# A change to a kernel

A Trainium2 kernel in raw Bass. Each change is traced through the code before it is run; then its result is given, and at the end why.

## The inputs

From the reference program:

~~~python
D_MODEL = 1024
BATCH = 1
SEQ = 1024
DEPTH = 1
HEAD_DIM = 64
CONV_WIDTH = D_MODEL // 2
CONV_K = 3
N_Q_HEADS = (D_MODEL // 2) // HEAD_DIM
N_KV_HEADS = 2
Q_PER_KV = N_Q_HEADS // N_KV_HEADS
ATTN_WIDTH = N_Q_HEADS * HEAD_DIM
KV_WIDTH = N_KV_HEADS * HEAD_DIM
MIX_WIDTH = CONV_WIDTH + ATTN_WIDTH
IN_WIDTH = 3 * CONV_WIDTH + ATTN_WIDTH + 2 * KV_WIDTH
WINDOW = 128
BLOCK = 128
N_BUCKETS = 32
MAX_DISTANCE = 128
N_EXPERTS = 32
TOP_K = 4
D_FF = D_MODEL
SWIGLU_LIMIT = 7.0
SWIGLU_ALPHA = 1.702
MOE_BLOCK = 128
EPS = 1e-5
kernel_name = "hymba_conv_swa_sink_t5_moe_block"
_drawn_inputs = setup_inputs
def setup_inputs(seed: int = 0) -> dict:
    key = jax.random.key(seed)
    ks = jax.random.split(key, 20)
    f32 = jnp.float32
    nrm = lambda k, shape, s: jax.random.normal(k, shape, f32) * s
    return {
        "x": nrm(ks[0], (BATCH, SEQ, D_MODEL), 1.0),
        "norm_mix": 1.0 + nrm(ks[1], (DEPTH, D_MODEL), 0.02),
        "w_in": nrm(ks[2], (DEPTH, D_MODEL, IN_WIDTH), D_MODEL ** -0.5),
        "b_in": nrm(ks[3], (DEPTH, IN_WIDTH), 0.02),
        "conv_w": nrm(ks[4], (DEPTH, CONV_K, CONV_WIDTH), CONV_K ** -0.5),
        "q_norm": 1.0 + nrm(ks[5], (DEPTH, HEAD_DIM), 0.02),
        "k_norm": 1.0 + nrm(ks[6], (DEPTH, HEAD_DIM), 0.02),
        "sinks": nrm(ks[7], (DEPTH, N_Q_HEADS), 1.0),
        "rel_bias": nrm(ks[8], (N_BUCKETS, N_Q_HEADS), 0.1),
        "out_norm_conv": 1.0 + nrm(ks[9], (DEPTH, CONV_WIDTH), 0.02),
        "out_norm_attn": 1.0 + nrm(ks[10], (DEPTH, ATTN_WIDTH), 0.02),
        "w_out": nrm(ks[11], (DEPTH, MIX_WIDTH, D_MODEL), MIX_WIDTH ** -0.5),
        "b_out": nrm(ks[12], (DEPTH, D_MODEL), 0.02),
        "norm_ffn": 1.0 + nrm(ks[13], (DEPTH, D_MODEL), 0.02),
        "w_router": nrm(ks[14], (DEPTH, D_MODEL, N_EXPERTS), D_MODEL ** -0.5),
        "b_router": nrm(ks[15], (DEPTH, N_EXPERTS), 0.01),
        "w1": nrm(ks[16], (DEPTH, N_EXPERTS, D_MODEL, 2 * D_FF), D_MODEL ** -0.5),
        "b1": nrm(ks[17], (DEPTH, N_EXPERTS, 2 * D_FF), 0.02),
        "w2": nrm(ks[18], (DEPTH, N_EXPERTS, D_FF, D_MODEL), D_FF ** -0.5),
        "b2": nrm(ks[19], (DEPTH, N_EXPERTS, D_MODEL), 0.02),
    }
def setup_inputs(seed=0):
    import zlib
    import numpy as np
    out = dict(_drawn_inputs(seed))
    spreads = {}
    factors = {'sinks': 5.325, 'b1': 6.852, 'b2': 7.921}
    for name, (base, spread) in spreads.items():
        noise = np.random.default_rng([zlib.crc32(name.encode()), seed]).standard_normal(out[name].shape)
        drawn = base * np.exp(spread * noise) if base else spread * noise
        out[name] = __import__('jax').numpy.asarray(drawn.astype(out[name].dtype))
    for name, factor in factors.items():
        out[name] = (out[name] * factor).astype(out[name].dtype)
    return out
~~~

## The kernel

This version passes the check below. Parts that the changes do not touch are left out, as marked.

~~~python
from contextlib import ExitStack
import numpy as np
import concourse.bass as bass
from concourse import mybir
ALU = mybir.AluOpType
ACT = mybir.ActivationFunctionType
F32 = mybir.dt.float32
BF16 = mybir.dt.bfloat16
I32 = mybir.dt.int32
U32 = mybir.dt.uint32
AX_X = mybir.AxisListType.X
P = 128
D = 1024
S = 1024
NB = S // P
KD = D // P
CW = 512
CC = CW // P
HD = 64
NH = 8
HALF = NH // 2
NKV = 2
AW = NH * HD
KVW = NKV * HD
QKV0 = 3 * CW
IN_W = 3 * CW + AW + 2 * KVW
NBUCKET = 32
MAX_DISTANCE = 128
NE = 32
TOP_K = 4
LIMIT = 7.0
ALPHA = 1.702
EPS = 1e-5
MASKED = -1e30
CAP = 256
SIZE_STEP = 8
SIZES = tuple(range(P, 209, SIZE_STEP)) + (CAP,)
PIECES = 12
P1 = 8
LOADS = PIECES // 2
PW = 256
REL_W = 384
C_ID, C_TRI, C_IOTA, C_ONES, C_E, C_PART, C_TOK, C_HOT = 0, 128, 256, 512, 640, 672, 673, 689
C_MASK = C_HOT + REL_W
C_FLIP = C_MASK + REL_W
C_W = C_FLIP + P
def constants():
    c = np.zeros((P, C_W), np.float32)
    p = np.arange(P)
    c[:, C_ID:C_ID + P] = np.eye(P)
    c[:, C_TRI:C_TRI + P] = p[:, None] < p[None, :]
    c[:, C_IOTA:C_IOTA + CAP] = np.arange(CAP)
    c[:, C_ONES:C_ONES + P] = 1.0
    c[:, C_E:C_E + NE] = np.arange(NE)
    c[:, C_PART] = p
    tok = p[:, None] + P * np.arange(NB)[None, :]
    c[:, C_TOK:C_TOK + NB] = tok // 32
    c[:, C_TOK + NB:C_TOK + 2 * NB] = tok % 32
    half = NBUCKET // 2
    rel = 255 - np.arange(REL_W)
    n = np.maximum(rel, 1).astype(np.float32)
    large = half + (np.log(n / half) / np.log(MAX_DISTANCE / half) * (NBUCKET - half)).astype(np.int32)
# ... lines 63 to 68 left out
    def __init__(self, sem, unit=1, credit=0):
        self.sem, self.unit, self.credit = sem, unit, credit
    def of(self, t):
        n = t + (1 + self.credit)
        return n if self.unit == 1 else n * self.unit
class Steps:
    def __init__(self, sem, per):
        self.sem, self.per, self.n = sem, per, 0
    def did(self, ins):
        ins.then_inc(self.sem, 1)
        self.n += 1
    def value(self, t):
        return t * self.per + self.n
# ... lines 82 to 85 left out
def head_of(s):
    return HALF * (s // HALF) + 2 * (s % 2) + s % HALF // 2
def mixer(nc, x_rows, out_rows, h2_rows, rel_rows, norm_mix, w_in, b_in, conv_w, q_norm, k_norm, sinks,
          rel_bias, out_norm_conv, out_norm_attn, w_out, b_out, norm_ffn, w_router, b_router, const,
          cst, picked, gates, before):
    ident = cst[:, C_ID:C_ID + P]
    with ExitStack() as ctx:
        def sb(name, shape, dt=F32):
            return ctx.enter_context(nc.sbuf_tensor(name, shape, dt))
        def ps(name, shape):
            return ctx.enter_context(nc.psum_tensor(name, shape, F32))
        all_sems = []
        def sem(name):
            all_sems.append(ctx.enter_context(nc.semaphore(name)))
            return all_sems[-1]
        credited = []
        def event(name, unit=1, credit=0):
            e = Event(sem(name), unit, credit)
            if credit:
                credited.append(e)
            return e
# ... lines 107 to 162 left out
        def cols(n):
            used[0] += n
            return small[:, used[0] - n:used[0]]
# ... lines 166 to 202 left out
        x_turned = [event("x_turned_a"), event("x_turned_b")]
# ... lines 204 to 281 left out
        def wait(eng, e, t):
            eng.wait_ge(e.sem, e.of(t))
        @block.sync
        def _(sp):
            w_rows = w_in[0].rearrange("(k p) n -> p k n", p=P)
            sp.dma_start(x_in[:], x_rows[0:P, :]).then_inc(x_loaded.sem, 16)
            for dst, src in early:
                sp.dma_start(dst, src).then_inc(early_loaded, 16)
            for i in range(2):
                part = slice(i * KD // 2, (i + 1) * KD // 2)
                sp.dma_start(w_in_sb[:, part, QKV0:IN_W], w_rows[:, part, QKV0:IN_W]).then_inc(qkv_w_loaded[i], 16)
            sp.dma_start(b_qkv_row[:], b_in[0, QKV0:IN_W].partition_broadcast(P)).then_inc(qkv_b_loaded, 16)
            sp.wait_ge(rel_made, 1)
            sp.dma_start(rel_rows, rel_row).then_inc(rel_stored, 16)
            def load_conv_w(c):
                for j in range(3):
                    first = j * CW + c * P
                    sp.dma_start(w_in_sb[:, :, first:first + P], w_rows[:, :, first:first + P]).then_inc(conv_w_loaded[c], 16)
            load_conv_w(0)
            sp.wait_ge(rel_stored, 16)
            slanted = bass.AP(tensor=rel_rows.tensor, offset=0, ap=[[1, P], [REL_W, NH], [1, 2 * P]])
            sp.dma_start(probs[:], slanted).then_inc(bias_loaded, 16)
            for c in range(1, CC):
                load_conv_w(c)
            for dst, src in late:
                sp.dma_start(dst, src).then_inc(late_loaded, 16)
            sp.dma_start(w_out_sb[:], w_out[0].rearrange("(k p) n -> p k n", p=P)).then_inc(out_w_loaded, 16)
            def load_block(n, rows):
                wait(sp, x_normed, n)
                sp.dma_start(x_in[:], rows).then_inc(x_loaded.sem, 16)
            def load_residual(t):
                wait(sp, x1_ready, t - 1)
                sp.dma_start(x_res[:], x_rows[bass.ds(t * P, P), :]).then_inc(res_loaded.sem, 16)
            with sp.Fori(0, NB - 1) as t:
                load_block(t, x_rows[bass.ds((t + 1) * P, P), :])
                load_residual(t)
            load_residual(NB - 1)
# ... lines 319 to 440 left out
            def mean(ss, ms, width):
                return nc.vector.tensor_scalar(ms, ss, 1.0 / width, EPS, ALU.mult, ALU.add)
# ... lines 443 to 496 left out
            def then_wait(t, ins):
                vstep.did(ins)
                dve.wait_ge(vstep.sem, vstep.value(t))
# ... lines 500 to 632 left out
            def turn_x(n, i):
                for k in range(4 * i, 4 * i + 4):
                    last = pe.transpose(ps_c[:, i, (k % 4) * P:(k % 4 + 1) * P], xn[:, k * P:(k + 1) * P], ident)
                last.then_inc(x_turned[i].sem, 1)
# ... lines 637 to 766 left out
                one_block(t, True)
            one_block(NB - 1, False)
def experts(nc, h2_rows, out_rows, w1, b1, w2, b2, cst, picked, gates, before):
    ident = cst[:, C_ID:C_ID + P]
    ones = cst[:, C_ONES:C_ONES + P]
    last_size = len(SIZES) - 1
    second_rows = ((SIZES.index(144), 16), (SIZES.index(192), 64), (last_size, P))
    with ExitStack() as ctx:
        def sb(name, shape, dt=F32):
            return ctx.enter_context(nc.sbuf_tensor(name, shape, dt))
        def ps(name, shape):
            return ctx.enter_context(nc.psum_tensor(name, shape, F32))
        def sem(name):
            return ctx.enter_context(nc.semaphore(name))
        credited = []
        def event(name, unit=1, credit=0):
            e = Event(sem(name), unit, credit)
            if credit:
                credited.append(e)
            return e
        def wait(eng, e, t):
            eng.wait_ge(e.sem, e.of(t))
        w_slot = sb("w_slot", [P, LOADS, KD, 2 * PW])
        b1T = sb("b1T", [P, 2 * P1, NE])
        b2T = sb("b2T", [P, KD, NE])
        b1_cur = sb("b1_cur", [P, 2 * P1])
        b2_cur = sb("b2_cur", [P, KD])
        place = sb("place", [P, NB, NE])
        gate_parts = sb("gate_parts", [P, NB, 3, NE], BF16)
        base_row = sb("base_row", [P, P])
        job_row = sb("job_row", [1, 2 * P], I32)
        jobs = sb("jobs", [1, 2], I32)
        iota_b = sb("iota_b", [P, CAP], BF16)
        place_cur = sb("place_cur", [P, NB])
        token = sb("token", [P, NB])
        match = sb("match", [P, NB, CAP], BF16)
        entry = sb("entry", [P, NB, 5], BF16)
        list_sb = sb("list_sb", [P, 2, 5])
        gate_next = sb("gate_next", [P, 2])
        idx_next = sb("idx_next", [P, 2], I32)
        gate_cur = sb("gate_cur", [P, 2])
        idx_cur = sb("idx_cur", [P, 2], I32)
        x_got = sb("x_got", [P, 2, D])
        xT = sb("xT", [P, KD, CAP])
        glu = sb("glu", [P, 3, CAP])
        lin = sb("lin", [P, 3, CAP])
        sig = sb("sig", [P, 3, CAP])
        act_T = sb("act_T", [P, P1, CAP])
        yT = sb("yT", [P, KD, CAP])
        b2_rows = yT[:].rearrange("p m n -> p (m n)")[:, 0:D]
        y_rows = sb("y_rows", [P, 2, D])
        carrier = sb("carrier", [P, 3])
        counts = sb("counts", [P, NE])
        rank = sb("rank", [P, NB, NE])
        other = sb("other", [P, NB, NE])
        n_jobs = sb("n_jobs", [P, NE])
        over = sb("over", [P, 2, NE])
        last_job = sb("last_job", [P, NE])
# ... lines 825 to 831 left out
        earlier = sb("earlier", [P, P])
        order = sb("order", [P, P])
        ends = sb("ends", [1, len(SIZES)], I32)
        narrow = sb("narrow", [P, 8])
        ps_unit = [ps(f"ps_unit{i}", [P, 2, CAP]) for i in range(3)]
        ps_list = ps("ps_list", [P, 512])
        ps_x = [ps(f"ps_x{i}", [P, 2, CAP]) for i in range(2)]
        ps_y = [ps(f"ps_y{i}", [P, 2, 2, P]) for i in range(2)]
        biases_turned = sem("biases_turned")
        biases_read = sem("biases_read")
        carrier_cleared = sem("carrier_cleared")
        buffers = sem("expert_buffers_cleared")
        counters_copied = sem("counters_copied")
        ranked = sem("ranked")
        fields_ready = sem("fields_ready")
        keys_spread = sem("keys_spread")
        order_ready = sem("order_ready")
        fields_spread = sem("fields_spread")
        table_ready = sem("table_ready")
        rstep = Steps(sem("routing_step"), 0)
        units_cleared = sem("units_cleared")
        place_taken = event("place_taken")
        entry_ready = event("entry_ready")
        matched = event("matched")
        gate_summed = event("gate_summed")
        listed = event("listed")
        list_read = event("list_read")
        idx_ready = event("idx_ready")
        gathered_a = event("gathered_a", 16)
        gathered_b = event("gathered_b", 16)
        x_turned = [event(f"x_rows_turned{i}") for i in range(4)]
        xT_ready = [event(f"xT_ready{i}") for i in range(4)]
        w_loaded = [event(f"w_loaded{i}", 16) for i in range(LOADS)]
        unit_done = [event(f"unit_done{p}", 1, 1) for p in range(PIECES)]
        unit_read = [event(f"unit_read{p}", 1, 1) for p in range(PIECES)]
        b1_ready = event("b1_ready")
        cur_ready = event("cur_ready")
        b2_ready = event("b2_ready")
        glu_ready = [event(f"glu_ready{p}") for p in range(P1)]
        sig_ready = [event(f"sig_ready{p}") for p in range(P1)]
        scaled = [event(f"scaled{p}") for p in range(P1)]
        act_ready = [event(f"act_ready{p}") for p in range(P1)]
        y_turned = [event(f"y_turned{i}") for i in range(4)]
        y_read = [event(f"y_read{i}", 1, 1) for i in range(4)]
        pool_moved = Event(sem("pool_moved"), 32, 1)
        carried = [event(f"carried{i}", 1, 1) for i in range(2)]
        TABLES = 4
        block = ctx.enter_context(nc.Block())
        def job_loop(eng):
            eng.wait_ge(table_ready, TABLES)
            n = eng.value_load(jobs[0:1, 0:1], min_val=1, max_val=NE + S * TOP_K // CAP)
            return eng.Fori(0, n)
        def expert_of(eng, q):
            return eng.value_load(job_row[0:1, bass.ds(q, 1)], min_val=0, max_val=NE - 1)
        def size_at(q):
            return job_row[0:1, bass.ds(q + P, 1)]
        def size_of(eng, q):
            return eng.value_load(size_at(q), min_val=0, max_val=last_size)
        @block.sync
        def _(sp):
            def load_pieces(i, e):
                w, first = (w1, 2 * i * PW) if 2 * i < P1 else (w2, (2 * i - P1) * PW)
                src = w[0, e, :, first:first + 2 * PW].rearrange("o (k p) f -> p (o k) f", p=P)
                sp.dma_start(w_slot[:, i, :, :], src).then_inc(w_loaded[i].sem, 16)
            sp.wait_ge(pool_moved.sem, 32)
            with job_loop(sp) as q:
                e = expert_of(sp, q)
                for i in range(LOADS):
                    wait(sp, unit_done[2 * i + 1], q - 1)
                    load_pieces(i, bass.ds(e, 1))
        @block.gpsimd
        def _(pool):
            pool.dma_start(y_rows[0:NE, :, :].rearrange("e h f -> e (h f)"), b1[0]).then_inc(pool_moved.sem, 16)
            pool.dma_start(b2_rows[0:NE, :], b2[0]).then_inc(pool_moved.sem, 16)
            for e in credited:
                pool.sem_inc(e.sem, e.unit * e.credit)
            nc.gpsimd.memset(carrier[:], 0.0).then_inc(carrier_cleared, 1)
            nc.gpsimd.memset(x_got[:], 0.0).then_inc(buffers, 1)
            pool.wait_ge(carrier_cleared, 1)
            def second_block(size, move):
                (small, a), (middle, b), (_, c) = second_rows
                with pool.If(size > small):
                    with pool.If(size > middle):
                        move(c)
                    with pool.Else():
                        move(b)
                with pool.Else():
                    move(a)
            def carry_wait(q, i):
                wait(pool, carried[i], q - 1)
                nc.gpsimd.tensor_tensor(carrier[:, i:i + 1], carrier[:, 2:3], carrier[:, 2:3],
                                        ALU.add).then_inc(carried[i].sem, 1)
            def get(done, i, n):
                nc.gpsimd.indirect_dma_start(
                    out=x_got[0:n, i, :], out_offset=None, in_=h2_rows,
                    in_offset=bass.IndirectOffsetOnAxis(ap=idx_next[0:n, i:i + 1], axis=0)).then_inc(done.sem, 16)
            def gather(t):
                get(gathered_a, 0, P)
                second_block(size_of(pool, t), lambda n: get(gathered_b, 1, n))
            def scatter(t):
                def put(i, n):
                    nc.gpsimd.indirect_dma_start(
                        out=out_rows, out_offset=bass.IndirectOffsetOnAxis(ap=idx_cur[0:n, i:i + 1], axis=0),
                        in_=y_rows[0:n, i, :], in_offset=None, compute_op=ALU.add).then_inc(pool_moved.sem, 16)
                put(0, P)
                second_block(size_of(pool, t), lambda n: put(1, n))
            pool.wait_ge(buffers, 1)
            wait(pool, idx_ready, 0)
            get(gathered_a, 0, P)
            get(gathered_b, 1, P)
            with job_loop(pool) as q:
                wait(pool, x_turned[3], q)
                wait(pool, idx_ready, q + 1)
                carry_wait(q, 0)
                gather(q + 1)
                wait(pool, pool_moved, q - 1)
                wait(pool, y_read[3], q)
                carry_wait(q, 1)
                scatter(q)
            pool.wait_ge(gathered_a.sem, 16)
            n = pool.value_load(jobs[0:1, 0:1], min_val=1, max_val=NE + S * TOP_K // CAP)
            wait(pool, pool_moved, n - 1)
        @block.scalar
        def _(act):
            nc.scalar.copy(iota_b[:], cst[:, C_IOTA:C_IOTA + CAP]).then_inc(counters_copied, 1)
            nc.scalar.copy(entry[:, :, 0], cst[:, C_TOK:C_TOK + NB]).then_inc(counters_copied, 1)
            nc.scalar.copy(entry[:, :, 1], cst[:, C_TOK + NB:C_TOK + 2 * NB]).then_inc(counters_copied, 1)
            for bank in (*(u[:].rearrange("p u n -> p (u n)") for u in ps_unit),
                         *(y[:].rearrange("p h u n -> p (h u n)") for y in ps_y)):
                nc.scalar.activation(bank, cst[:, 0:2 * CAP], ACT.Copy, scale=0.0).then_inc(units_cleared, 1)
            act.wait_ge(biases_read, 3)
            with job_loop(act) as q:
                e = expert_of(act, q)
                wait(act, unit_read[PIECES - 1], q - 1)
                nc.scalar.copy(b2_cur[:], b2T[:, :, bass.ds(e, 1)].rearrange("p m o -> p (m o)")).then_inc(b2_ready.sem, 1)
                for p in range(P1):
                    wait(act, glu_ready[p], q)
                    nc.scalar.activation(sig[:, p % 3, :], glu[:, p % 3, :], ACT.Sigmoid,
                                         scale=ALPHA).then_inc(sig_ready[p].sem, 1)
                wait(act, b2_ready, q)
                for p in range(P1, PIECES):
                    wait(act, unit_done[p], q)
                    for u in range(2):
                        m = 2 * (p - P1) + u
                        last = nc.scalar.activation(yT[:, m, :], ps_unit[p % 3][:, u, :], ACT.Identity,
                                                    bias=b2_cur[:, m:m + 1])
                    last.then_inc(unit_read[p].sem, 1)
        @block.vector
        def _(dve):
            v = nc.vector
            def then_wait(ins):
                rstep.did(ins)
                dve.wait_ge(rstep.sem, rstep.n)
            def match_tokens(t, e, base):
                v.tensor_scalar(place_cur[:], place[:, :, e].rearrange("p b o -> p (b o)"),
                                base, None, ALU.subtract).then_inc(place_taken.sem, 1)
                v.tensor_copy(entry[:, :, 2:5], gate_parts[:, :, :, e].rearrange("p b g o -> p b (g o)"))
                wait(dve, place_taken, t)
                for b in range(NB):
                    last = v.tensor_scalar(match[:, b, :], iota_b[:], place_cur[:, b:b + 1], None, ALU.is_equal)
                last.then_inc(matched.sem, 1)
            def read_list(t):
                wait(dve, listed, t)
                lists = ps_list[:, 0:10].rearrange("p (h f) -> p h f", h=2)
                v.tensor_copy(list_sb[:], lists).then_inc(list_read.sem, 1)
                wait(dve, list_read, t)
                v.scalar_tensor_tensor(out=idx_next[:], in0=list_sb[:, :, 0], scalar=32.0, in1=list_sb[:, :, 1],
                                       op0=ALU.mult, op1=ALU.add).then_inc(idx_ready.sem, 1)
                v.tensor_reduce(gate_next[:], list_sb[:, :, 2:5], AX_X, ALU.add).then_inc(gate_summed.sem, 1)
# ... lines 1001 to 1033 left out
            assert SIZES[:-1] == tuple(SIZES[0] + SIZE_STEP * i for i in range(last_size))
            then_wait(v.tensor_scalar(limits[:, 0, :], cst[:, C_IOTA:C_IOTA + last_size], float(SIZE_STEP), float(SIZES[0]),
                                      ALU.mult, ALU.add))
            then_wait(v.tensor_scalar(limits[:, 1, :], limits[:, 0, :], narrow[:, 4:5], None, ALU.is_lt))
            then_wait(v.tensor_reduce(fields[:, 1:2], limits[:, 1, :], AX_X, ALU.add))
            v.tensor_scalar(narrow[:, 5:6], narrow[:, 0:1], NE - 0.5, 4096.0, ALU.is_gt, ALU.mult)
            then_wait(v.scalar_tensor_tensor(out=narrow[:, 6:7], in0=fields[:, 1:2], scalar=-float(P), in1=job,
                                             op0=ALU.mult, op1=ALU.add))
            then_wait(v.tensor_tensor(order_key[:], narrow[:, 5:6], narrow[:, 6:7], ALU.add))
            then_wait(v.tensor_scalar(reached[:, 0, :], cst[:, C_IOTA:C_IOTA + len(SIZES)], float(P),
                                      float(P * (1 - last_size)), ALU.mult, ALU.add))
            v.tensor_scalar(reached[:, 1, :], reached[:, 0, :], order_key[:], None, ALU.is_gt).then_inc(fields_ready, 1)
            dve.wait_ge(keys_spread, 1)
            then_wait(v.tensor_scalar(earlier[:], ps_list[:, 2 * P:3 * P], order_key[:], None, ALU.is_lt))
            then_wait(v.tensor_reduce(order_rank[:], earlier[:], AX_X, ALU.add))
            v.tensor_copy(ends[:], ps_list[0:1, 3 * P:3 * P + len(SIZES)]).then_inc(table_ready, 1)
            v.tensor_scalar(order[:], cst[:, C_IOTA:C_IOTA + P], order_rank[:], None, ALU.is_equal).then_inc(order_ready, 1)
            dve.wait_ge(fields_spread, 1)
            v.tensor_copy(jobs[0:1, 0:1], last_job[0:1, NE - 1:NE]).then_inc(table_ready, 1)
            v.tensor_copy(job_row[:], ps_list[0:1, P:3 * P]).then_inc(table_ready, 1)
            v.tensor_copy(base_row[:], ps_list[:, 3 * P:4 * P]).then_inc(table_ready, 1)
            dve.wait_ge(table_ready, TABLES)
            match_tokens(0, bass.ds(expert_of(dve, 0), 1), base_row[:, 0:1])
            def read_xT(t, i):
                wait(dve, x_turned[i], t)
                v.tensor_copy(xT[:, 2 * i:2 * i + 2, :], ps_x[i % 2][:]).then_inc(xT_ready[i].sem, 1)
            def clip(q, p):
                wait(dve, unit_done[p], q)
                v.tensor_scalar(glu[:, p % 3, :], ps_unit[p % 3][:, 0, :], b1_cur[:, 2 * p:2 * p + 1], LIMIT,
                                ALU.add, ALU.min).then_inc(glu_ready[p].sem, 1)
                v.tensor_scalar(lin[:, p % 3, :], ps_unit[p % 3][:, 1, :], b1_cur[:, 2 * p + 1:2 * p + 2], LIMIT + 1.0,
                                ALU.add, ALU.min).then_inc(unit_read[p].sem, 1)
            def finish(q, p):
                wait(dve, sig_ready[p], q)
                v.tensor_tensor(sig[:, p % 3, :], sig[:, p % 3, :], glu[:, p % 3, :], ALU.mult).then_inc(scaled[p].sem, 1)
                wait(dve, scaled[p], q)
                v.scalar_tensor_tensor(out=act_T[:, p, :], in0=lin[:, p % 3, :], scalar=1.0 - LIMIT, in1=sig[:, p % 3, :],
                                       op0=ALU.max, op1=ALU.mult).then_inc(act_ready[p].sem, 1)
            def read_y(q, i):
                wait(dve, y_turned[i], q)
                for h in range(2):
                    last = v.tensor_scalar(y_rows[:, h, i * PW:(i + 1) * PW],
                                           ps_y[i % 2][:, h, :, :].rearrange("p u c -> p (u c)"),
                                           gate_cur[:, h:h + 1], None, ALU.mult)
                last.then_inc(y_read[i].sem, 1)
            dve.wait_ge(biases_turned, 1)
            turned = ps_x[0][:].rearrange("p a b -> p (a b)").rearrange("p (j u e) -> p j u e", u=2, e=NE)
            b1_units = b1T[:].rearrange("p (j u) e -> p j u e", u=2)
            v.tensor_copy(b1_units[:, :, 0, :], turned[:, :, 0, :]).then_inc(biases_read, 1)
            v.tensor_scalar(b1_units[:, :, 1, :], turned[:, :, 1, :], 1.0, None, ALU.add).then_inc(biases_read, 1)
            v.tensor_copy(b2T[:], ps_x[1][:].rearrange("p a b -> p (a b)")[:, 0:KD * NE].rearrange(
                "p (m e) -> p m e", e=NE)).then_inc(biases_read, 1)
            read_list(0)
            for i in range(4):
                read_xT(0, i)
            dve.wait_ge(biases_read, 3)
            with job_loop(dve) as q:
                e = expert_of(dve, q)
                e_next = expert_of(dve, q + 1)
                v.tensor_copy(b1_cur[:], b1T[:, :, bass.ds(e, 1)].rearrange("p m o -> p (m o)")).then_inc(b1_ready.sem, 1)
                wait(dve, b1_ready, q)
                for p in range(P1):
                    if p >= 1:
# ... lines 1097 to 1100 left out
                    if p == 3:
                        wait(dve, gate_summed, q)
                        wait(dve, pool_moved, q - 1)
                        v.tensor_copy(idx_cur[:], idx_next[:])
                        v.tensor_copy(gate_cur[:], gate_next[:]).then_inc(cur_ready.sem, 1)
                        wait(dve, cur_ready, q)
                        read_list(q + 1)
                finish(q, P1 - 1)
                for i in range(4):
                    if i >= 1:
                        read_y(q, i - 1)
                    read_xT(q + 1, i)
                read_y(q, 3)
        @block.tensor
        def _(pe):
            def list_tokens(t):
                wait(pe, matched, t)
                for h in range(2):
                    for b in range(NB):
                        last = pe.matmul(ps_list[:, 5 * h:5 * h + 5], match[:, b, h * P:(h + 1) * P], entry[:, b, :],
                                         start=(b == 0), stop=(b == NB - 1))
                last.then_inc(listed.sem, 1)
            def turn_x(t, i):
                if i == 0:
                    wait(pe, gathered_a, t)
                    wait(pe, gathered_b, t)
                if i >= 2:
                    wait(pe, xT_ready[i - 2], t)
                for c in range(2):
                    for h in range(2):
                        k = 2 * i + c
                        last = pe.transpose(ps_x[i % 2][:, c, h * P:(h + 1) * P], x_got[:, h, k * P:(k + 1) * P], ident)
                last.then_inc(x_turned[i].sem, 1)
            def turn_y(q, i, n):
                wait(pe, unit_read[P1 + i], q)
                wait(pe, y_read[(i + 2) % 4], q - 1 if i < 2 else q)
                for u in range(2):
                    for h in range(1 if n <= P else 2):
                        last = pe.transpose(ps_y[i % 2][:, h, u, :], yT[:, 2 * i + u, h * P:(h + 1) * P], ident)
                last.then_inc(y_turned[i].sem, 1)
            def piece(q, p, n):
# ... lines 1142 to 1145 left out
                for u in range(2):
                    for k in range(KD):
# ... lines 1148 to 1155 left out
                        last = pe.matmul(ps_unit[p % 3][:, u, 0:n], w, moving[:, k, 0:n],
                                         start=(k == 0), stop=(k == KD - 1))
                last.then_inc(unit_done[p].sem, 1)
            def run_job(q, n):
                for p in range(PIECES):
# ... lines 1161 to 1166 left out
                    if p > P1:
                        if p == PIECES - 1:
                            turn_x(q + 1, 2)
                        turn_y(q, p - P1 - 1, n)
                turn_x(q + 1, 3)
                turn_y(q, 3, n)
            def run_size(v, lo, hi):
                with pe.If(lo < hi):
                    with pe.Fori(lo, hi) as q:
                        run_job(q, SIZES[v])
            pe.matmul(ps_list[:, 0:NB * NE], cst[:, C_TRI:C_TRI + P], picked[:].rearrange("p b e -> p (b e)"),
                      start=True, stop=False)
            pe.matmul(ps_list[:, 0:NB * NE], ones, before[:, 0:NB, :].rearrange("p b e -> p (b e)"),
                      start=False, stop=True)
            pe.matmul(ps_list[:, NB * NE:NB * NE + NE], ones, before[:, NB, :], start=True, stop=True).then_inc(ranked, 1)
            pe.wait_ge(pool_moved.sem, 32)
            for m in range(2 * P1):
                first = (m // 2) * PW + m % 2
# ... lines 1185 to 1192 left out
            pe.matmul(ps_list[:, 3 * P:3 * P + len(SIZES)], ones, reached[:, 1, :], start=True,
                      stop=True).then_inc(keys_spread, 1)
            pe.wait_ge(order_ready, 1)
            for f in range(3):
# ... lines 1197 to 1199 left out
            list_tokens(0)
            pe.wait_ge(biases_read, 3)
            pe.wait_ge(units_cleared, 5)
            for i in range(4):
                turn_x(0, i)
            pe.wait_ge(table_ready, TABLES)
            most = NE + S * TOP_K // CAP
            at = [0] + [pe.value_load(ends[0:1, i:i + 1], min_val=0, max_val=most) for i in range(len(SIZES))]
            for i in range(len(SIZES)):
                run_size(last_size - i, at[i], at[i + 1])
def program(nc, x, norm_mix, w_in, b_in, conv_w, q_norm, k_norm, sinks, rel_bias, out_norm_conv,
            out_norm_attn, w_out, b_out, norm_ffn, w_router, b_router, w1, b1, w2, b2, const, out):
    x_rows = x.rearrange("o s d -> (o s) d")
    out_rows = out.rearrange("o s d -> (o s) d")
    h2_rows = nc.dram_tensor("h2_rows", (S, D), F32, kind="Internal").ap()
    rel_rows = nc.dram_tensor("rel_rows", (NH, REL_W), F32, kind="Internal").ap()
    with ExitStack() as ctx:
        cst = ctx.enter_context(nc.sbuf_tensor("cst", [P, C_HOT], F32))
        picked = ctx.enter_context(nc.sbuf_tensor("picked", [P, NB, NE], F32))
        gates = ctx.enter_context(nc.sbuf_tensor("gates", [P, NB, NE], F32))
        before = ctx.enter_context(nc.sbuf_tensor("before", [P, NB + 1, NE], F32))
        mixer(nc, x_rows, out_rows, h2_rows, rel_rows, norm_mix, w_in, b_in, conv_w, q_norm, k_norm, sinks,
              rel_bias, out_norm_conv, out_norm_attn, w_out, b_out, norm_ffn, w_router, b_router, const,
              cst, picked, gates, before)
        experts(nc, h2_rows, out_rows, w1, b1, w2, b2, cst, picked, gates, before)
_INS = ["x", "norm_mix", "w_in", "b_in", "conv_w", "q_norm", "k_norm", "sinks", "rel_bias", "out_norm_conv",
        "out_norm_attn", "w_out", "b_out", "norm_ffn", "w_router", "b_router", "w1", "b1", "w2", "b2"]
def kernel(**inputs):
# ... lines 1228 to 1233 left out
    for name in _INS:
        a = _np.ascontiguousarray(inputs[name])
        arrays[f"in_{name}_dram"] = a
        args.append(nc.dram_tensor(f"in_{name}_dram", a.shape, _mybir.dt.from_np(a.dtype), kind="ExternalInput").ap())
    const = constants()
    arrays["const_dram"] = const
    args.append(nc.dram_tensor("const_dram", const.shape, F32, kind="ExternalInput").ap())
    args.append(nc.dram_tensor("out_dram", (1, S, D), F32, kind="ExternalOutput").ap())
# ... lines 1242 to 1245 left out
~~~

## The check

Each version is built for the chip and then run in the instruction-level simulator with its race detector on. The run must end, and the outputs must be finite and agree with the reference within bounds. A version can fail by a data race, a semaphore race, a deadlock, NaN or inf, wrong values, a read of memory that it has not written, or a refusal by the build. The simulator fills memory that was never written with NaN and refuses most reads of bytes that still belong to an earlier tile.

## Change 1, to the kernel above

~~~diff
--- before.py
+++ after.py
@@ -39,8 +39,13 @@
 P1 = 8
 LOADS = PIECES // 2
 PW = 256
+LW = 2 * PW
+W1_LOADS = P1 // 2
+PARTS = 3
+BIAS_W = 3 * D
 REL_W = 384
-C_ID, C_TRI, C_IOTA, C_ONES, C_E, C_PART, C_TOK, C_HOT = 0, 128, 256, 512, 640, 672, 673, 689
+C_ID, C_TRI, C_IOTA, C_ONES, C_E, C_PART, C_TOK, C_HOT = 0, 128, 256, 512, 640, 672, 673, 690
+C_EXPERT = C_HOT - 1
 C_MASK = C_HOT + REL_W
 C_FLIP = C_MASK + REL_W
 C_W = C_FLIP + P
@@ -53,6 +58,7 @@
     c[:, C_ONES:C_ONES + P] = 1.0
     c[:, C_E:C_E + NE] = np.arange(NE)
     c[:, C_PART] = p
+    c[:, C_EXPERT] = p % NE
     tok = p[:, None] + P * np.arange(NB)[None, :]
     c[:, C_TOK:C_TOK + NB] = tok // 32
     c[:, C_TOK + NB:C_TOK + 2 * NB] = tok % 32
@@ -770,6 +776,7 @@
     ident = cst[:, C_ID:C_ID + P]
     ones = cst[:, C_ONES:C_ONES + P]
     last_size = len(SIZES) - 1
+    most_jobs = NE + S * TOP_K // CAP
     second_rows = ((SIZES.index(144), 16), (SIZES.index(192), 64), (last_size, P))
     with ExitStack() as ctx:
         def sb(name, shape, dt=F32):
@@ -791,9 +798,13 @@
         b2T = sb("b2T", [P, KD, NE])
         b1_cur = sb("b1_cur", [P, 2 * P1])
         b2_cur = sb("b2_cur", [P, KD])
+        bias_rows = sb("bias_rows", [PARTS * NE, BIAS_W])
+        bias_parts = sb("bias_parts", [PARTS * NE, BIAS_W], BF16)
+        chosen = sb("chosen", [PARTS * NE, P], BF16)
         place = sb("place", [P, NB, NE])
         gate_parts = sb("gate_parts", [P, NB, 3, NE], BF16)
         base_row = sb("base_row", [P, P])
+        expert_row = sb("expert_row", [P, P])
         job_row = sb("job_row", [1, 2 * P], I32)
         jobs = sb("jobs", [1, 2], I32)
         iota_b = sb("iota_b", [P, CAP], BF16)
@@ -812,6 +823,7 @@
         lin = sb("lin", [P, 3, CAP])
         sig = sb("sig", [P, 3, CAP])
         act_T = sb("act_T", [P, P1, CAP])
+        act_rows = sb("act_rows", [P, 2, PW])
         yT = sb("yT", [P, KD, CAP])
         b2_rows = yT[:].rearrange("p m n -> p (m n)")[:, 0:D]
         y_rows = sb("y_rows", [P, 2, D])
@@ -837,6 +849,10 @@
         ps_list = ps("ps_list", [P, 512])
         ps_x = [ps(f"ps_x{i}", [P, 2, CAP]) for i in range(2)]
         ps_y = [ps(f"ps_y{i}", [P, 2, 2, P]) for i in range(2)]
+        ps_hid = [ps_unit[i][:].rearrange("p u n -> p (u n)") for i in range(2)]
+        ps_act = ps_unit[2][:].rearrange("p c (u n) -> p c u n", u=2)
+        ps_out = [y[:].rearrange("p h u n -> p (h u n)") for y in ps_y]
+        ps_rows = [x[:].rearrange("p c (h n) -> p (c h) n", h=2) for x in ps_x]
         biases_turned = sem("biases_turned")
         biases_read = sem("biases_read")
         carrier_cleared = sem("carrier_cleared")
@@ -850,6 +866,8 @@
         table_ready = sem("table_ready")
         rstep = Steps(sem("routing_step"), 0)
         units_cleared = sem("units_cleared")
+        parts_loaded = sem("bias_parts_loaded")
+        part_made = sem("bias_part_made")
         place_taken = event("place_taken")
         entry_ready = event("entry_ready")
         matched = event("matched")
@@ -873,14 +891,30 @@
         act_ready = [event(f"act_ready{p}") for p in range(P1)]
         y_turned = [event(f"y_turned{i}") for i in range(4)]
         y_read = [event(f"y_read{i}", 1, 1) for i in range(4)]
+        w_used = [unit_done[2 * i + 1] for i in range(LOADS)]
+        chosen_ready = event("chosen_ready")
+        hid_read = [event(f"hid_read{c}", 1, 1) for c in range(W1_LOADS)]
+        out_read = [event(f"out_read{m}", 1, 1) for m in range(2)]
+        min_ready = [event(f"min_ready{c}") for c in range(W1_LOADS)]
+        sigmoid_ready = [event(f"sigmoid_ready{c}") for c in range(W1_LOADS)]
+        gated_ready = [event(f"gated_ready{c}") for c in range(W1_LOADS)]
+        rows_ready = [event(f"rows_ready{c}") for c in range(W1_LOADS)]
+        act_turned = [event(f"act_turned{c}") for c in range(W1_LOADS)]
+        actT_ready = [event(f"actT_ready{c}") for c in range(W1_LOADS)]
         pool_moved = Event(sem("pool_moved"), 32, 1)
+        rows_moved = Event(sem("rows_moved"), 16, 1)
         carried = [event(f"carried{i}", 1, 1) for i in range(2)]
-        TABLES = 4
+        TABLES = 5
         block = ctx.enter_context(nc.Block())
         def job_loop(eng):
             eng.wait_ge(table_ready, TABLES)
-            n = eng.value_load(jobs[0:1, 0:1], min_val=1, max_val=NE + S * TOP_K // CAP)
+            n = eng.value_load(jobs[0:1, 0:1], min_val=1, max_val=most_jobs)
             return eng.Fori(0, n)
+        def job_counts(eng):
+            eng.wait_ge(table_ready, TABLES)
+            wide = eng.value_load(ends[0:1, last_size - 1:last_size], min_val=0, max_val=most_jobs)
+            narrow_jobs = eng.value_load(jobs[0:1, 1:2], min_val=0, max_val=most_jobs)
+            return wide, narrow_jobs
         def expert_of(eng, q):
             return eng.value_load(job_row[0:1, bass.ds(q, 1)], min_val=0, max_val=NE - 1)
         def size_at(q):
@@ -897,7 +931,7 @@
             with job_loop(sp) as q:
                 e = expert_of(sp, q)
                 for i in range(LOADS):
-                    wait(sp, unit_done[2 * i + 1], q - 1)
+                    wait(sp, w_used[i], q - 1)
                     load_pieces(i, bass.ds(e, 1))
         @block.gpsimd
         def _(pool):
@@ -939,18 +973,50 @@
             wait(pool, idx_ready, 0)
             get(gathered_a, 0, P)
             get(gathered_b, 1, P)
-            with job_loop(pool) as q:
-                wait(pool, x_turned[3], q)
-                wait(pool, idx_ready, q + 1)
-                carry_wait(q, 0)
-                gather(q + 1)
-                wait(pool, pool_moved, q - 1)
-                wait(pool, y_read[3], q)
-                carry_wait(q, 1)
-                scatter(q)
+            wait(pool, gathered_a, 0)
+            wait(pool, gathered_b, 0)
+            pool.dma_start(bias_rows[0:NE, 0:2 * D], b1[0]).then_inc(rows_moved.sem, 16)
+            pool.dma_start(bias_rows[0:NE, 2 * D:BIAS_W], b2[0]).then_inc(parts_loaded, 16)
+            for g in range(1, PARTS):
+                pool.dma_start(bias_rows[g * NE:(g + 1) * NE, 0:2 * D], b1[0]).then_inc(parts_loaded, 16)
+                pool.dma_start(bias_rows[g * NE:(g + 1) * NE, 2 * D:BIAS_W], b2[0]).then_inc(parts_loaded, 16)
+            pool.wait_ge(rows_moved.sem, 16)
+            pool.wait_ge(parts_loaded, 16 * (2 * PARTS - 1))
+            for g in range(PARTS):
+                rows = slice(0, (PARTS - g) * NE)
+                if g > 0:
+                    nc.gpsimd.tensor_tensor(bias_rows[rows, :], bias_rows[rows, :], bias_parts[rows, :],
+                                            ALU.subtract).then_inc(part_made, 1)
+                    pool.wait_ge(part_made, 2 * g)
+                nc.gpsimd.tensor_copy(bias_parts[rows, :], bias_rows[rows, :]).then_inc(part_made, 1)
+                pool.wait_ge(part_made, 2 * g + 1)
+            wide, narrow_jobs = job_counts(pool)
+            with pool.If(wide > 0):
+                with pool.Fori(0, wide) as q:
+                    wait(pool, x_turned[3], q)
+                    wait(pool, idx_ready, q + 1)
+                    carry_wait(q, 0)
+                    gather(q + 1)
+                    wait(pool, pool_moved, q - 1)
+                    wait(pool, y_read[3], q)
+                    carry_wait(q, 1)
+                    scatter(q)
+            with pool.If(narrow_jobs > 0):
+                with pool.Fori(0, narrow_jobs) as t:
+                    q = t + wide
+                    wait(pool, x_turned[3], q)
+                    wait(pool, idx_ready, q + 1)
+                    carry_wait(q, 0)
+                    get(gathered_a, 0, P)
+                    wait(pool, rows_moved, t - 1)
+                    wait(pool, out_read[1], t)
+                    carry_wait(q, 1)
+                    nc.gpsimd.indirect_dma_start(
+                        out=out_rows, out_offset=bass.IndirectOffsetOnAxis(ap=idx_cur[:, 0:1], axis=0),
+                        in_=y_rows[:, 0, :], in_offset=None, compute_op=ALU.add).then_inc(rows_moved.sem, 16)
             pool.wait_ge(gathered_a.sem, 16)
-            n = pool.value_load(jobs[0:1, 0:1], min_val=1, max_val=NE + S * TOP_K // CAP)
-            wait(pool, pool_moved, n - 1)
+            wait(pool, pool_moved, wide - 1)
+            wait(pool, rows_moved, narrow_jobs - 1)
         @block.scalar
         def _(act):
             nc.scalar.copy(iota_b[:], cst[:, C_IOTA:C_IOTA + CAP]).then_inc(counters_copied, 1)
@@ -960,7 +1026,7 @@
                          *(y[:].rearrange("p h u n -> p (h u n)") for y in ps_y)):
                 nc.scalar.activation(bank, cst[:, 0:2 * CAP], ACT.Copy, scale=0.0).then_inc(units_cleared, 1)
             act.wait_ge(biases_read, 3)
-            with job_loop(act) as q:
+            def wide_job(q):
                 e = expert_of(act, q)
                 wait(act, unit_read[PIECES - 1], q - 1)
                 nc.scalar.copy(b2_cur[:], b2T[:, :, bass.ds(e, 1)].rearrange("p m o -> p (m o)")).then_inc(b2_ready.sem, 1)
@@ -976,6 +1042,23 @@
                         last = nc.scalar.activation(yT[:, m, :], ps_unit[p % 3][:, u, :], ACT.Identity,
                                                     bias=b2_cur[:, m:m + 1])
                     last.then_inc(unit_read[p].sem, 1)
+            def narrow_job(t, q):
+                for c in range(W1_LOADS):
+                    wait(act, min_ready[c], t)
+                    nc.scalar.activation(sig[:, c % 2, :], glu[:, c % 2, :], ACT.Sigmoid,
+                                         scale=ALPHA).then_inc(sigmoid_ready[c].sem, 1)
+                wait(act, cur_ready, q)
+                for m in range(2):
+                    wait(act, w_used[W1_LOADS + m], q)
+                    nc.scalar.activation(y_rows[:, 0, m * LW:(m + 1) * LW], ps_out[m], ACT.Identity,
+                                         scale=gate_cur[:, 0:1]).then_inc(out_read[m].sem, 1)
+            wide, narrow_jobs = job_counts(act)
+            with act.If(wide > 0):
+                with act.Fori(0, wide) as q:
+                    wide_job(q)
+            with act.If(narrow_jobs > 0):
+                with act.Fori(0, narrow_jobs) as t:
+                    narrow_job(t, t + wide)
         @block.vector
         def _(dve):
             v = nc.vector
@@ -1047,6 +1130,8 @@
             then_wait(v.tensor_scalar(earlier[:], ps_list[:, 2 * P:3 * P], order_key[:], None, ALU.is_lt))
             then_wait(v.tensor_reduce(order_rank[:], earlier[:], AX_X, ALU.add))
             v.tensor_copy(ends[:], ps_list[0:1, 3 * P:3 * P + len(SIZES)]).then_inc(table_ready, 1)
+            v.tensor_tensor(jobs[0:1, 1:2], last_job[0:1, NE - 1:NE],
+                            ps_list[0:1, 3 * P + last_size - 1:3 * P + last_size], ALU.subtract).then_inc(table_ready, 1)
             v.tensor_scalar(order[:], cst[:, C_IOTA:C_IOTA + P], order_rank[:], None, ALU.is_equal).then_inc(order_ready, 1)
             dve.wait_ge(fields_spread, 1)
             v.tensor_copy(jobs[0:1, 0:1], last_job[0:1, NE - 1:NE]).then_inc(table_ready, 1)
@@ -1084,10 +1169,11 @@
             v.tensor_copy(b2T[:], ps_x[1][:].rearrange("p a b -> p (a b)")[:, 0:KD * NE].rearrange(
                 "p (m e) -> p m e", e=NE)).then_inc(biases_read, 1)
             read_list(0)
+            then_wait(v.tensor_copy(expert_row[:], ps_list[:, P:2 * P]))
             for i in range(4):
                 read_xT(0, i)
             dve.wait_ge(biases_read, 3)
-            with job_loop(dve) as q:
+            def wide_job(q):
                 e = expert_of(dve, q)
                 e_next = expert_of(dve, q + 1)
                 v.tensor_copy(b1_cur[:], b1T[:, :, bass.ds(e, 1)].rearrange("p m o -> p (m o)")).then_inc(b1_ready.sem, 1)
@@ -1111,6 +1197,71 @@
                         read_y(q, i - 1)
                     read_xT(q + 1, i)
                 read_y(q, 3)
+            def match_narrow(t, e, base):
+                v.tensor_scalar(place_cur[:], place[:, :, e].rearrange("p b o -> p (b o)"),
+                                base, None, ALU.subtract).then_inc(place_taken.sem, 1)
+                v.tensor_copy(entry[:, :, 2:5], gate_parts[:, :, :, e].rearrange("p b g o -> p b (g o)"))
+                wait(dve, place_taken, t)
+                for b in range(NB):
+                    last = v.tensor_scalar(match[:, b, 0:P], iota_b[:, 0:P], place_cur[:, b:b + 1], None, ALU.is_equal)
+                last.then_inc(matched.sem, 1)
+            def read_narrow_list(t):
+                wait(dve, listed, t)
+                v.tensor_copy(list_sb[:, 0, :], ps_list[:, 0:5]).then_inc(list_read.sem, 1)
+                wait(dve, list_read, t)
+                v.scalar_tensor_tensor(out=idx_next[:, 0:1], in0=list_sb[:, 0, 0:1], scalar=32.0, in1=list_sb[:, 0, 1:2],
+                                       op0=ALU.mult, op1=ALU.add).then_inc(idx_ready.sem, 1)
+                v.tensor_reduce(gate_next[:, 0:1], list_sb[:, 0, 2:5], AX_X, ALU.add).then_inc(gate_summed.sem, 1)
+            def clip_rows(t, q, c):
+                wait(dve, w_used[c], q)
+                pairs = ps_hid[c % 2].rearrange("p (f u) -> p f u", u=2)
+                v.tensor_scalar(glu[:, c % 2, :], pairs[:, :, 0], LIMIT, None, ALU.min).then_inc(min_ready[c].sem, 1)
+                v.tensor_scalar(lin[:, c % 2, :], pairs[:, :, 1], LIMIT, -LIMIT, ALU.min,
+                                ALU.max).then_inc(hid_read[c].sem, 1)
+            def finish_rows(t, c):
+                wait(dve, sigmoid_ready[c], t)
+                v.tensor_tensor(sig[:, c % 2, :], sig[:, c % 2, :], glu[:, c % 2, :],
+                                ALU.mult).then_inc(gated_ready[c].sem, 1)
+                wait(dve, gated_ready[c], t)
+                v.scalar_tensor_tensor(out=act_rows[:, c % 2, :], in0=lin[:, c % 2, :], scalar=1.0, in1=sig[:, c % 2, :],
+                                       op0=ALU.add, op1=ALU.mult).then_inc(rows_ready[c].sem, 1)
+            def read_actT(t, c):
+                wait(dve, act_turned[c], t)
+                v.tensor_copy(act_T[:, 2 * c:2 * c + 2, 0:P], ps_act[:, c % 2, :, :]).then_inc(actT_ready[c].sem, 1)
+            def read_rows(t, i):
+                wait(dve, x_turned[i], t)
+                first = 4 * (i // 2)
+                v.tensor_copy(xT[:, first:first + 4, 0:P], ps_rows[i // 2]).then_inc(xT_ready[i].sem, 1)
+            def narrow_job(t, q):
+                e_next = expert_of(dve, q + 1)
+                wait(dve, w_used[LOADS - 1], q - 1)
+                v.tensor_scalar(chosen[:], cst[0:PARTS * NE, C_EXPERT:C_EXPERT + 1].broadcast_to([PARTS * NE, P]),
+                                expert_row[0:PARTS * NE, bass.ds(q, 1)], None, ALU.is_equal).then_inc(chosen_ready.sem, 1)
+                for c in range(W1_LOADS):
+                    clip_rows(t, q, c)
+                    if c >= 1:
+                        read_actT(t, c - 1)
+                    if c == 0:
+                        match_narrow(q + 1, bass.ds(e_next, 1), base_row[:, bass.ds(q + 1, 1)])
+                    finish_rows(t, c)
+                    if c == 1:
+                        wait(dve, gate_summed, q)
+                        wait(dve, pool_moved, wide - 1)
+                        wait(dve, rows_moved, t - 1)
+                        v.tensor_copy(idx_cur[:, 0:1], idx_next[:, 0:1])
+                        v.tensor_copy(gate_cur[:, 0:1], gate_next[:, 0:1]).then_inc(cur_ready.sem, 1)
+                        wait(dve, cur_ready, q)
+                        read_narrow_list(q + 1)
+                read_actT(t, W1_LOADS - 1)
+                read_rows(q + 1, 1)
+                read_rows(q + 1, 3)
+            wide, narrow_jobs = job_counts(dve)
+            with dve.If(wide > 0):
+                with dve.Fori(0, wide) as q:
+                    wide_job(q)
+            with dve.If(narrow_jobs > 0):
+                with dve.Fori(0, narrow_jobs) as t:
+                    narrow_job(t, t + wide)
         @block.tensor
         def _(pe):
             def list_tokens(t):
@@ -1170,6 +1321,67 @@
                         turn_y(q, p - P1 - 1, n)
                 turn_x(q + 1, 3)
                 turn_y(q, 3, n)
+            def list_rows(t):
+                wait(pe, matched, t)
+                for b in range(NB):
+                    last = pe.matmul(ps_list[:, 0:5], match[:, b, 0:P], entry[:, b, :], start=(b == 0), stop=(b == NB - 1))
+                last.then_inc(listed.sem, 1)
+            def turn_rows(t, i):
+                if i == 1:
+                    wait(pe, gathered_a, t)
+                for c in range(4):
+                    k = 4 * (i // 2) + c
+                    last = pe.transpose(ps_rows[i // 2][:, c, :], x_got[:, 0, k * P:(k + 1) * P], ident)
+                last.then_inc(x_turned[i].sem, 1)
+            def turn_act(t, c):
+                wait(pe, rows_ready[c], t)
+                if c >= 2:
+                    wait(pe, actT_ready[c - 2], t)
+                for u in range(2):
+                    last = pe.transpose(ps_act[:, c % 2, u, :], act_rows[:, c % 2, u * P:(u + 1) * P], ident)
+                last.then_inc(act_turned[c].sem, 1)
+            def first_layer(t, q, c):
+                wait(pe, w_loaded[c], q)
+                wait(pe, hid_read[(c + 2) % W1_LOADS], t - 1 if c < 2 else t)
+                for k in range(KD):
+                    if c == 0 and k % 4 == 0:
+                        wait(pe, xT_ready[2 * (k // 4) + 1], q)
+                    pe.matmul(ps_hid[c % 2], xT[:, k, 0:P], w_slot[:, c, k, :], start=(k == 0), stop=False)
+                if c == 0:
+                    wait(pe, chosen_ready, t)
+                pe.matmul(ps_hid[c % 2], chosen[:], bias_parts[:, c * LW:(c + 1) * LW],
+                          start=False, stop=True).then_inc(w_used[c].sem, 1)
+            def second_layer(t, q, m, ks):
+                for k in ks:
+                    if k == 0:
+                        wait(pe, w_loaded[W1_LOADS + m], q)
+                        wait(pe, out_read[m], t - 1)
+                    if m == 0 and k % 2 == 0:
+                        wait(pe, actT_ready[k // 2], t)
+                    pe.matmul(ps_out[m], act_T[:, k, 0:P], w_slot[:, W1_LOADS + m, k, :], start=(k == 0), stop=False)
+            def add_out_bias(q, m):
+                first = 2 * D + m * LW
+                pe.matmul(ps_out[m], chosen[:], bias_parts[:, first:first + LW],
+                          start=False, stop=True).then_inc(w_used[W1_LOADS + m].sem, 1)
+            def narrow_job(t, q):
+                wait(pe, y_read[2], wide - 1)
+                wait(pe, y_read[3], wide - 1)
+                first_layer(t, q, 0)
+                first_layer(t, q, 1)
+                list_rows(q + 1)
+                turn_act(t, 0)
+                first_layer(t, q, 2)
+                turn_act(t, 1)
+                first_layer(t, q, 3)
+                turn_act(t, 2)
+                second_layer(t, q, 0, range(0, 6))
+                turn_act(t, 3)
+                turn_rows(q + 1, 1)
+                turn_rows(q + 1, 3)
+                second_layer(t, q, 1, range(0, 6))
+                for m in range(2):
+                    second_layer(t, q, m, range(6, KD))
+                    add_out_bias(q, m)
             def run_size(v, lo, hi):
                 with pe.If(lo < hi):
                     with pe.Fori(lo, hi) as q:
@@ -1203,10 +1415,14 @@
             for i in range(4):
                 turn_x(0, i)
             pe.wait_ge(table_ready, TABLES)
-            most = NE + S * TOP_K // CAP
-            at = [0] + [pe.value_load(ends[0:1, i:i + 1], min_val=0, max_val=most) for i in range(len(SIZES))]
-            for i in range(len(SIZES)):
+            wide, narrow_jobs = job_counts(pe)
+            at = [0] + [pe.value_load(ends[0:1, i:i + 1], min_val=0, max_val=most_jobs) for i in range(last_size)]
+            for i in range(last_size):
                 run_size(last_size - i, at[i], at[i + 1])
+            pe.wait_ge(part_made, 2 * PARTS - 1)
+            with pe.If(narrow_jobs > 0):
+                with pe.Fori(0, narrow_jobs) as t:
+                    narrow_job(t, t + wide)
 def program(nc, x, norm_mix, w_in, b_in, conv_w, q_norm, k_norm, sinks, rel_bias, out_norm_conv,
             out_norm_attn, w_out, b_out, norm_ffn, w_router, b_router, w1, b1, w2, b2, const, out):
     x_rows = x.rearrange("o s d -> (o s) d")
~~~

### Trace

**Step 1. The hunks.**
- Constants: `LW`=512, `W1_LOADS`=4, `PARTS`=3, `BIAS_W`=3072; `C_HOT` 690, `C_EXPERT` 689 holds `p % NE`.
- SBUF: `bias_rows`, `bias_parts`, `chosen`, `expert_row`, `act_rows`.
- PSUM views: `ps_hid`=`ps_unit[0..1]`, `ps_act`=`ps_unit[2]`, `ps_out`=`ps_y`, `ps_rows`=`ps_x`.
- 34 new semaphores; `w_used[i]`=`unit_done[2i+1]`; `TABLES` 5; `job_counts`.
- SP: renamed wait.
- Pool: bias split, wide loop, narrow loop on `rows_moved`.
- ACT, DVE, PE: `narrow_job`; DVE also writes `jobs[0,1]` and `expert_row`.

**Step 2. Space.** `C_TOK` ends at 673+16=689, so the new column overlaps nothing. New SBUF is 12288+6144+256+512+2048=21248 bytes. The printed old tensors come to about 171,000 (`w_slot` 98304), so the total is near 192,000 against about 212,992. Semaphores in `experts` go from 106 to 140, of 256 on the core. No PSUM tensor is added.

**Step 3. Job counts.** `SIZES` has 12 entries, `last_size`=11. The key is `job - 128*size`; `reached[10]` = 1280−1280 = 0, so `ends[10]` counts jobs of size index ≥1. That is `wide`, and `jobs[0,1]` = total − wide. `table_ready` gets five increments (`ends`, both `jobs` cells, `job_row`, `base_row`), matching `TABLES`. The new `tensor_tensor` has one PSUM input and precedes the instruction that raises `order_ready`, which gates PE's next `ps_list` writes.

**Step 4. Bias split.** Six DMAs fill 96×3072: one on `rows_moved` (16), five on `parts_loaded` (80), both awaited in full. g=0 copies rows 0:96 (`part_made` 1). g=1 subtracts and copies rows 0:64 (2, 3). g=2 does rows 0:32 (4, 5). Rows 64+e, 32+e, e hold high, middle and low parts, and `chosen` selects exactly those three. Each Pool step waits on the one before; PE waits for 5. All operands are SBUF.

**Step 5. Is `expert_row` valid?** It copies `ps_list[:, P:2P]`, the columns that give `job_row` its experts. `list_tokens(0)` writes only columns 0:10, and `start=True` clears bits, not data (the Trainium skill, "PSUM — Partial Sum Buffer"). The copy follows `wait(dve, listed, 0)` and is closed by `then_wait` before `matched` rises again. The writing matmuls (lines 1197 to 1199) and the load of `cst` are left out.

**Step 6. Counters at the handover**, with wide=W.
- `w_used` has credit 1 and rises once per job of either kind: `clip_rows` at q=W waits W+2.
- `x_turned[1]`, `[3]`, `xT_ready[1]`, `[3]`, `gathered_a`, `cur_ready`, `matched`, `listed`, `carried` keep counting in q. Indices 0, 2 and `gathered_b` stop, and no narrow line waits on them.
- `hid_read`: c=0 waits `[2]` at t−1, value 1 at t=0 (the credit); c=2 waits `[0]` at t, value 2.
- `rows_moved.of(t-1)` = 16(t+1): 16 at t=0 is the `b1` DMA; 32 at t=1 needs scatter 0. The closing wait, 16(narrow+1), equals the final count.
- W=0: `y_read.of(-1)`=1 and `pool_moved.of(-1)`=32 are met by the credit and the two first DMAs.

**Step 7. Can PE overwrite a bank at the handover?** `wait(pe, y_read[3], wide - 1)` and `[2]` free both `ps_y` banks. The last wide `turn_y` calls waited on `unit_read[8..11]`, which cover all three `ps_unit` banks. `turn_rows` follows the `xT_ready[1]` and `[3]` waits in `first_layer` c=0, so both `ps_x` banks have been read.

**Step 8. `ps_act` holds both halves in one bank. Can `turn_act(c)` collide with `read_actT(c-1)`?** `turn_act` waits only on `actT_ready[c-2]` and `rows_ready[c]`. The DVE order is `clip_rows(c)`, `read_actT(c-1)`, `finish_rows(c)`. `rows_ready[c]` comes from the second instruction of `finish_rows`, behind `wait(dve, gated_ready[c], t)` on the first. The Trainium skill, "VectorE: DVE Perf Modes", describes a pipeline flush after each DVE op, warns that it is no visibility fence for the very next op, and notes that one intervening op removes the staleness. Here a whole completed instruction lies between the copy and the signal. `read_actT(t,3)` likewise precedes `rows_ready[0]` of t+1.

**Step 9. SBUF reuse in the narrow loop.**
- `glu`, `lin`, `sig` slot c%2: `clip_rows(c+2)` comes after `read_actT(c)`, whose `act_turned[c]` implies `rows_ready[c]`; ACT's next `sig` write waits `min_ready[c+2]`.
- `act_rows` slot 0 at c=2 follows `wait act_turned[1]`. Matmuls complete in program order (the Trainium skill, "TensorE: Matmul & The Clock Gate"), so turn 0 is done.
- `act_T` and `xT` are rewritten only after `act_turned` / `x_turned`, raised by PE instructions later than their readers.
- `chosen` waits `w_used[5]` at q−1, the last `add_out_bias`.
- `y_rows[:,0]`: ACT waits `cur_ready`, which follows `pool_moved` W−1 and `rows_moved` t−1. The same chain keeps the accumulating scatters apart, and `gate_cur` is rewritten only after scatter t−1, which waited `out_read[1]`.
- `idx_next` for q+2 is written after `read_rows(q+1)`, which implies `gathered_a` q+1. `x_got` is refilled after `x_turned[3]`.

**Step 10. Accumulation and values.** `ps_hid[c%2]` takes eight K-chunks from `start=(k == 0)`, then the K=96 bias matmul: 512 columns, one bank. `ps_out[0]` and `[1]` are open together but in separate banks. `actT_ready[0..2]` gate k=0,2,4 and `[3]` gates k=6 at m=0, before m=1 reaches k=6. Slot 4+m holds `w2` columns 512m onward, matching bias offset `2*D + m*LW`. The printed `first = (m // 2) * PW + m % 2` pairs gate and linear columns at offsets 0 and 1, as `pairs` does; chunk c gives features 256c onward, stored in `act_T[2c+u]`. Clip to ±7 plus 1 equals the old min 8, max −6 on the shifted value. Every region read (`glu` 256 columns, `act_T` and `xT` 0:128) is written first.

**Step 11. Is there a cycle?** One trip: `chosen` → layer 0 → clip 0, match → layer 1, `list_rows` → sigmoid, finish 0 → `turn_act(0)`. At c=1 DVE needs scatter t−1, which needs only job t−1. `read_narrow_list(q+1)` releases the gather that `turn_rows` awaits. ACT meets `cur_ready` after four sigmoids, none of which depends on ACT's later work. SP waits only on job q−1. On the last trip, job q+1 is prepared and its gather is awaited by PE.

**Step 12. Weighing.** No printed line yields a certain fault. The riskiest new access is the transpose into `ps_act` beside the DVE copy from the same bank, closed by `wait(pe, rows_ready[c], t)`. Lesser risks are a limit of the build on registers or semaphores with the added `If` and `Fori` blocks, and the unseen writer of `expert_row`'s source. The version is expected to pass.

Verdict before the run: it passes the check (chance of passing: 68 in 100).

### Result

The version passed the check. It also gave the right result on a Trainium2 chip.

## Why change 1 passed

A near version failed with a data race:

~~~text
PsumBankConflict: PSUM bank conflict (core 0): PE WRITE(ps_list) and the earlier DVE READ(ps_list) both use PSUM bank 3, partitions 0-31, and nothing orders them: the earlier instruction is DVE instruction #607 and engine PE is only synchronized with DVE instructions through #606.
Prior Instruction I-1855 : DVE TensorCopy out=[dt.float32@expert_row_set:[[128, 128], [1, 128]]] in=[dt.float32@ps_list_set+128:[[512, 128], [1, 128]]]  update:S[routing_step]++1
[cut]
~~~

From that version to this one:

~~~diff
--- before.py
+++ after.py
@@ -1140,5 +1140,4 @@
             dve.wait_ge(table_ready, TABLES)
             match_tokens(0, bass.ds(expert_of(dve, 0), 1), base_row[:, 0:1])
-            then_wait(v.tensor_copy(expert_row[:], ps_list[:, P:2 * P]))
             def read_xT(t, i):
                 wait(dve, x_turned[i], t)
@@ -1171,4 +1170,5 @@
                 "p (m e) -> p m e", e=NE)).then_inc(biases_read, 1)
             read_list(0)
+            then_wait(v.tensor_copy(expert_row[:], ps_list[:, P:2 * P]))
             for i in range(4):
                 read_xT(0, i)
@@ -1247,4 +1247,5 @@
                     if c == 1:
                         wait(dve, gate_summed, q)
+                        wait(dve, pool_moved, wide - 1)
                         wait(dve, rows_moved, t - 1)
                         v.tensor_copy(idx_cur[:, 0:1], idx_next[:, 0:1])
@@ -1260,5 +1261,4 @@
                     wide_job(q)
             with dve.If(narrow_jobs > 0):
-                wait(dve, pool_moved, wide - 1)
                 with dve.Fori(0, narrow_jobs) as t:
                     narrow_job(t, t + wide)
@@ -1365,4 +1365,6 @@
                           start=False, stop=True).then_inc(w_used[W1_LOADS + m].sem, 1)
             def narrow_job(t, q):
+                wait(pe, y_read[2], wide - 1)
+                wait(pe, y_read[3], wide - 1)
                 first_layer(t, q, 0)
                 first_layer(t, q, 1)
@@ -1414,12 +1416,10 @@
                 turn_x(0, i)
             pe.wait_ge(table_ready, TABLES)
+            wide, narrow_jobs = job_counts(pe)
             at = [0] + [pe.value_load(ends[0:1, i:i + 1], min_val=0, max_val=most_jobs) for i in range(last_size)]
             for i in range(last_size):
                 run_size(last_size - i, at[i], at[i + 1])
-            wide, narrow_jobs = job_counts(pe)
             pe.wait_ge(part_made, 2 * PARTS - 1)
             with pe.If(narrow_jobs > 0):
-                wait(pe, y_read[2], wide - 1)
-                wait(pe, y_read[3], wide - 1)
                 with pe.Fori(0, narrow_jobs) as t:
                     narrow_job(t, t + wide)
~~~

The access most easily broken is `then_wait(v.tensor_copy(expert_row[:], ps_list[:, P:2 * P]))`. Its columns 128:256 are disjoint from the 0:10 that `list_tokens` writes, but `ps_list`, 512 fp32 columns, is one bank. The deciding rule is the one the message enforces: two engines in one bank and quadrant collide even on disjoint columns.

In the near version the copy stood directly after `match_tokens(0, ...)`. That function's last instruction raises `matched`, which releases `list_tokens(0)` on PE. The copy's only signal is `routing_step`, which no printed PE line waits on. This fits the message: the copy is DVE instruction #607, and PE is synchronized only through #606. The message is cut before naming the PE write, but the matmuls of `list_tokens(0)` are the only PE writes to `ps_list` between `wait(pe, matched, t)` and PE's next wait on a DVE signal, `pe.wait_ge(biases_read, 3)`.

Here the copy follows `read_list(0)`, whose `wait(dve, listed, t)` holds it until those matmuls finish. `then_wait` holds DVE until the copy completes, so the next `matched` increment, which gates PE's next write to `ps_list`, comes later. The older copies into `job_row` and `base_row` are protected by `dve.wait_ge(table_ready, TABLES)` ahead of `match_tokens(0, ...)`.

The trace in hindsight. Step 5 decided it, closing the copy with `wait(dve, listed, 0)` and `then_wait`, though it asked about data validity and step 12 ranked `ps_act` riskier.

Step 1, "34 new semaphores": 2 plain, `chosen_ready`, 4 `hid_read`, 2 `out_read`, six lists of 4 and `rows_moved` give 2+1+4+2+24+1 = 34, so it stands.

Step 2, "106 to 140": 13 plain, 9 single events, 8, 6, 24, 3, 32, 8, 1 and 2 give 106, so it stands.



Step 5 rested on the left-out writer of `ps_list[:, P:2 * P]` and the load of `cst`; steps 2 and 7 rested partly on left-out buffers, `piece` and `run_job`. The result settles these, the build limits and the `ps_act` ordering.

To carry over. When a change adds a VectorE read of a PSUM tile that PE writes again, check by bank, not by column, that the read sits after the wait for PE's previous write and completes before the increment that releases PE's next one.
